# A change to a kernel

A Trainium2 kernel in Tile. Each change is traced through the code before it is run; then its result is given, and at the end why.

## The inputs

From the reference program:

~~~python
D_MODEL = 1024
BATCH = 1
SEQ = 512
DEPTH = 1
HEAD_DIM = 64
D_ATTN = D_MODEL // 2
D_RWKV = D_MODEL - D_ATTN
D_MIX = D_ATTN + D_RWKV
N_ATTN_HEADS = D_ATTN // HEAD_DIM
N_RWKV_HEADS = D_RWKV // HEAD_DIM
DILATED_BRANCHES = ((128, 1), (512, 4), (2048, 16))
Q_BLOCK = 128
LORA_DECAY = 32
LORA_AAA = 32
LORA_MV = 32
LORA_GATE = 96
D_FF = 4 * D_MODEL
NORM_EPS = 1e-6
GN_EPS = 64e-5
N_SHIFT = 3 * D_RWKV + LORA_DECAY + LORA_AAA + LORA_GATE
N_COLS_FIRST = 3 * D_ATTN + N_SHIFT
N_COLS_REST = N_COLS_FIRST + LORA_MV
N_ATTN_HEADS_2 = 8
ATTN_WIDTH = N_ATTN_HEADS_2 * HEAD_DIM
POOL_WIDTH = D_MODEL - ATTN_WIDTH
POOL_WINDOWS = (2, 4, 8, 16)
N_POOL_GROUPS = len(POOL_WINDOWS)
POOL_GROUP = POOL_WIDTH // N_POOL_GROUPS
IN_WIDTH = 3 * ATTN_WIDTH + POOL_WIDTH
MOBA_BLOCK = 256
MOBA_TOPK = 3
QUERY_CHUNK = 32
D_FF_2 = 4 * D_MODEL
EPS = 1e-6
_drawn_inputs = setup_inputs
def setup_inputs(seed=0):
    out = dict(first_inputs(seed))
    for name, value in second_inputs(seed + 1).items():
        if name != "x":
            out[name + "_2"] = value
    return out
def setup_inputs(seed=0):
    import zlib
    import numpy as np
    out = dict(_drawn_inputs(seed))
    spreads = {}
    factors = {'decay_up': 4.921,
     'aaa_a0': 3.62,
     'gn_w': 3.133,
     'gn_b': 8.0,
     'norm_mix_2': 7.107,
     'pool_scale_2': 21.851,
     'norm_mlp_2': 19.055,
     'norm_final_2': 7.401}
    for name, (base, spread) in spreads.items():
        noise = np.random.default_rng([zlib.crc32(name.encode()), seed]).standard_normal(out[name].shape)
        drawn = base * np.exp(spread * noise) if base else spread * noise
        out[name] = __import__('jax').numpy.asarray(drawn.astype(out[name].dtype))
    for name, factor in factors.items():
        out[name] = (out[name] * factor).astype(out[name].dtype)
    return out
~~~

## The kernel

This version passes the check below. Parts that the changes do not touch are left out, as marked.

~~~python
import math
from contextlib import ExitStack
import concourse.bass as bass
import concourse.tile as tile
from concourse import mybir
from concourse._compat import with_exitstack
from concourse.masks import make_identity
F32 = mybir.dt.float32
F32R = mybir.dt.float32r
BF = mybir.dt.bfloat16
I32 = mybir.dt.int32
AF = mybir.ActivationFunctionType
OP = mybir.AluOpType
AX = mybir.AxisListType
S, D, DA, DFF = 512, 1024, 512, 4096
NT = S // 128
KD = D // 128
H, HD = 8, 64
C = 64
NCH = S // C
# ... lines 21 to 23 left out
def kernel_body(
    ctx, tc, x, norm_mix_pre, norm_mix_post, norm_ffn_pre, norm_ffn_post, w_in_first, mu_shift,
    attn_out_gain, decay_w0, decay_up, aaa_a0, aaa_up, gate_up, k_k, k_a, r_k, gn_w, gn_b, w_out,
    w_ffn_up, w_ffn_down, norm_mix_2, w_in_2, w_pool_2, pool_scale_2, w_out_2, norm_mlp_2, w_up_2,
    w_down_2, norm_final_2, out, dbg=None,
):
    nc = tc.nc
    const = ctx.enter_context(tc.tile_pool(name="const", bufs=1))
    sb = ctx.enter_context(tc.tile_pool(name="sb", bufs=1))
# ... lines 33 to 41 stand in the diff
        return sb.tile([128, w], F32, tag="small", bufs=10, name=name)
    def tiny(name):
        return sb.tile([128, 2], F32, tag="tiny", bufs=16, name=name)
    def pt(shape, name):
        return ps.tile(shape, F32, tag="p", name=name)
    def dump(name, ap):
        if dbg is not None and name in dbg:
            nc.sync.dma_start(dbg[name], ap)
    clock = {"PE": 0.0, "V": 0.0, "A": 0.0, "G": 0.0, "D": 0.0}
    there = {}
    def at(x, eng=None):
# ... lines 53 to 56 left out
        t, by = there.get(x.tensor.name, (0.0, eng))
        return t + (0.06 if by == eng else 0.2)
    def ran(eng, dst, reads, cost, after=0.0):
# ... lines 60 to 65 left out
    class Engine:
        RATE = {"V": (0.07, 960), "A": (0.09, 1200), "G": (0.06, 460)}
        def __init__(self, eng, real):
            self.eng, self.real = eng, real
        def __getattr__(self, name):
            f = getattr(self.real, name)
            def call(*args, **kw):
# ... lines 73 to 75 left out
                fixed, rate = self.RATE[self.eng]
# ... lines 77 to 81 left out
    V, A, G = Engine("V", nc.vector), Engine("A", nc.scalar), Engine("G", nc.gpsimd)
    def dma(dst, src):
        ran("D", [dst], [src], math.prod(dst.shape) / 9e4, 2.0)
        nc.sync.dma_start(dst, src)
    queue, side = [], []
    owed = [0.0]
    def bg(*gens):
        queue.append([[g, 0.0] for g in gens])
    def fork(gen):
        if not queue:
            queue.append([])
        queue[0].append([gen, 0.0])
# ... lines 94 to 102 left out
        some = False
# ... lines 104 to 119 left out
    def alone(other=1.0):
        if not pull(2, other):
            t = [task[1] for task in (queue[0] if queue else []) + side[:1]]
            clock["PE"] = max(clock["PE"] + 0.05, min(t, default=0.0))
    def drain():
        while queue:
            alone(0.0)
    def mm(o, a, b, **kw):
        m, n = math.prod(a.shape[1:]), math.prod(b.shape[1:])
        cost = max(n, 128) / 2400 if a.dtype == F32R else max(0.022, (4 if a.shape[0] > 64 else 2) * n / 2400)
        ran("PE", [o], [a, b], cost)
        nc.tensor.matmul(o, a, b, **kw)
    def tr(o, a):
        ran("PE", [o], [a], 0.107)
        nc.tensor.transpose(o, a, ident)
# ... lines 135 to 138 left out
    def w_load():
        j = done["load"]
        if j < len(plan):
            src, shape = plan[j]
            r = sb.tile(shape, F32, tag="raw", bufs=RAW, name="raw")
# ... lines 144 to 146 left out
    def w_split():
        j = done["split"]
        if j < len(plan):
            shape = plan[j][1]
# ... lines 151 to 168 left out
    ATT_RW, RW_ATT = (0, 1, 2, 3, 4, 5, 6, 7), (4, 5, 6, 7, 0, 1, 2, 3)
    NA = 4
# ... lines 171 to 178 left out
        for ft in range(4):
# ... lines 180 to 182 left out
    def plan_out(w, *orders):
        for ks in orders:
            for k in ks:
                p_rows(w, k * 128, 128, 0, 1024)
    def plan_ffn(wu, wd):
        for half in range(2):
            if half == 0:
                for r in range(2):
                    for m in range(NA):
                        p_cols(wu, m * 128)
            for m in range(NA if half == 0 else 0, 16):
                p_cols(wu, half * 2048 + m * 128)
            for c in range(2):
# ... lines 196 to 202 stand in the diff
    for g in range(4):
        p_rows(w2, g * 256, 256, 1024, 512)
    for i in range(4):
        p_cols(w2, i * 128)
    for i in range(4):
        p_cols(w2, 1536 + i * 128)
    plan_out(w_out_2[0], RW_ATT, RW_ATT)
    plan_ffn(w_up_2[0], w_down_2[0])
    def mm3(o, lh, ll, rh, rl, first, last, rate=1, other=0.0):
        mm(o, lh, rh, start=first, stop=False)
        pull(rate, other)
        mm(o, lh, rl, start=False, stop=False)
        pull(rate, other)
        mm(o, ll, rh, start=False, stop=last)
        pull(rate, other)
    class Mixed:
# ... lines 219 to 222 left out
        def sl(self, q, t, part):
# ... lines 224 to 228 left out
    class Pair:
        def __init__(self, n, name):
            self.h, self.l = [], []
            for _ in range(n // 4):
                self.h.append(b8([128, 4, 512], F32R, name + "h"))
                self.l.append(b8([128, 4, 512], F32R, name + "l"))
        def sl(self, q, t, part):
            return (self.l if part else self.h)[q][:, :, t * 128:(t + 1) * 128]
        def hi(self, k, a=0, b=512):
            return self.h[k // 4][:, k % 4, a:b]
        def lo(self, k, a=0, b=512):
            return self.l[k // 4][:, k % 4, a:b]
# ... lines 241 to 246 left out
    def transpose_to(src, pair, q, t):
# ... lines 248 to 251 left out
        ho, lo = pair.sl(q, t, 0), pair.sl(q, t, 1)
        A.copy(ho, p)
        V.tensor_tensor(lo, p, ho.bitcast(F32), op=OP.subtract)
        yield
    def norm_T(src, gain, pair, t):
        h = t4([128, D], "hn")
        j = t2([128, D], "junk", BF)
        ss = small(1, "ss")
        A.activation(j, src, AF.Square, accum_out=ss)
        yield ss
        r = rstd_of(ss, 1, D, 1e-6)
# ... lines 263 to 281 stand in the diff
    def load_x(t):
        dma(xx[t], x[0, t * 128:(t + 1) * 128, :])
    grow = t4([1, D], "grow")
    dma(grow, norm_mix_pre[0:1])
    load_x(0)
    load_x(1)
    for t in range(2):
        w_load()
        load_x(2 + t)
    PW0, PA0, PKK, PKA, PRK, PMU, PML, PPS, NPR = 0, 4, 8, 12, 16, 20, 32, 34, 38
    prow = t2([NPR, 128], "prow")
    for r, src in ((PW0, decay_w0), (PA0, aaa_a0), (PKK, k_k), (PKA, k_a), (PPS, pool_scale_2)):
# ... lines 294 to 302 left out
    g1 = b8([128, D], F32, "g1")
# ... lines 304 to 312 left out
    ind2 = const.tile([128, 2], F32, name="ind2")
# ... lines 314 to 317 left out
        G.iota(d, pattern=[[-1, 512]], base=384, channel_multiplier=1, allow_small_or_imprecise_dtypes=True)
# ... lines 319 to 341 left out
        V.tensor_scalar(cnt, delta, 128.0, None, op0=OP.is_le)
# ... lines 343 to 350 left out
        V.tensor_scalar(m1, cnt, 0.0, BIG, op0=OP.is_equal, op1=OP.mult)
# ... lines 352 to 357 left out
        V.tensor_scalar(tmp, delta, 0.0, BIG, op0=OP.is_lt, op1=OP.mult)
# ... lines 359 to 361 left out
    def proj_feat(pair, a=0, b=512, rate=1, other=0.0, p=None):
        wh, wl = w_next()
        p = pt([128, 512], "pj") if p is None else p
        for k in range(KD):
            mm3(p[:, a:b], wh[:, k], wl[:, k], pair.hi(k, a, b), pair.lo(k, a, b), k == 0, k == KD - 1,
                rate, other / 3)
        return p
    def proj_tok(pair, rate=1):
        pv = [pt([128, 512], "pv") for _ in range(NT)]
        for g in range(4):
            wh, wl = w_next()
            for kk in range(2):
                k = 2 * g + kk
                for t in range(NT):
                    a, b_ = t * 128, (t + 1) * 128
# ... lines 377 to 379 left out
        for t in range(NT):
            (V.tensor_copy if t % 2 else A.copy)(dst[:, t, :], pv[t])
        return dst
    def proj_halves(pair, n, rate=1):
        ps_ = [pt([128, 512], "pj") for _ in range(n)]
        splitter[:] = [V]
        for a, b in ((0, 256), (256, 512)):
            for p in ps_:
                proj_feat(pair, a, b, rate, p=p)
            if a == 0:
                drain()
# ... lines 391 to 403 stand in the diff
    sxg = const.tile([128, 512], F32, name="sxg")
    bk = [b8([128, 2, 1024], F32, "bk") for _ in range(2)]
    xr = [b8([128, 2, 8, 2, 64], F32, "xr") for _ in range(2)]
# ... lines 407 to 412 stand in the diff
        s = t2([128, 512], "sh")
        G.memset(s[:, 0:1], 0.0)
# ... lines 415 to 421 stand in the diff
    splitter[:] = [G]
    w_split()
    def second_weight():
        yield hp.h[1]
        w_split()
    bg(g01[0], g01[1], second_weight())
    drain()
    splitter[:] = [V]
    bg(g01[2], g01[3])
    first = proj_halves(hp, NA)
    ups = t4([128, 2, 512], "ups")
    for r0, r1 in ((32, 64), (64, 128)):
# ... lines 434 to 441 left out
    ag = shift(first.pop(0), 13, "ag")
    A.activation(sxg, ag, AF.Sigmoid)
    for z in (tw, ag):
        for r0, r1 in ((32, 64), (64, 128)):
            G.memset(z[r0:r1], 0.0)
    def lora():
        for ft in range(4):
# ... lines 449 to 461 left out
    def turn(ft, v):
# ... lines 463 to 467 left out
        for q in range(2):
            for e in range(2):
                r0 = 64 * e
# ... lines 471 to 473 left out
    def heads(ft, k, r):
        b = bk[ft // 2][:, ft % 2]
        xa = xr[ft // 2][:, ft % 2]
        hd = b8([128, 4, 512], F32, "hd")
        P, Pi, km, aP = (hd[:, i] for i in range(4))
# ... lines 479 to 483 left out
        sq = t2([128, 512], "sq")
        A.activation(sq, k, AF.Square, scale=col(PKK + ft))
        V.scalar_tensor_tensor(km, km, 1.0, k, op0=OP.add, op1=OP.mult)
        yield
        A.activation(Pi, b[:, 512:1024], AF.Exp, scale=DECAY)
        yield hd
        G.tensor_copy(pcs[:, ft, :], ch(P)[:, :, C - 1])
        G.tensor_tensor(aP, b[:, 0:512], Pi, op=OP.mult)
        bb = b.rearrange("p (c s t) -> p c s t", s=4, t=C)
# ... lines 493 to 512 stand in the diff
        V.tensor_scalar(xa[:, :, 0, 0:1], ch(k)[:, :, 0:1], col(PKK + ft), None, op0=OP.mult)
        yield r
# ... lines 515 to 527 stand in the diff
            for c in range(4):
                tr(p[:, c, :], bp[:, 4 * q + c, :])
# ... lines 530 to 536 stand in the diff
    for ft in range(4):
        if first:
            z = [lambda p=p, i=i: shift(p, i * 4, "kr") for p, i in zip(first, (1, 0))]
# ... lines 540 to 546 stand in the diff
    for q in range(2):
        for c in range(4):
            r0 = 64 if c % 2 == 0 else 0
            G.memset(uv[q][r0:r0 + 64, c], 0.0)
    def attention(vt, mask, finish, lag=(2, 4)):
        units = [(ft, i, a) for ft in range(4) for i in range(NT) for a in range(2)]
        sc, pT, pvs, den, mxs = {}, {}, {}, {}, {}
        def scores(u):
            ft, i, a = units[u]
            n, r0 = (i + 1) * 128, a * 64
# ... lines 557 to 563 stand in the diff
                                   op0=OP.add, op1=OP.min, accum_out=mxs[ft, i][:, a:a + 1])
            A.activation(s[:, :n], s[:, :n], AF.Exp, bias=mxs[ft, i][:, a:a + 1], scale=-1.0,
                         accum_out=den[ft, i][:, a:a + 1])
            sc[u] = s
        def trans(u):
            ft, i, a = units[u]
            s = sc.pop(u)
            p = pt([128, 4, 128], "ptp")
            for j in range(i + 1):
                tr(p[:, j, :], s[:, j * 128:(j + 1) * 128])
            pT[u] = t2([128, 4, 128], "pT")
            (A.copy if a else V.tensor_copy)(pT[u][:, :i + 1], p[:, :i + 1])
        def values(u):
            ft, i, a = units[u]
            if a == 0:
                pvs[0] = pt([128, 2, 64], "pv")
            t, h = pT.pop(u), 2 * ft + a
            for j in range(i + 1):
                mm(pvs[0][:, a, :], t[:, j, :], vt[:, j, h * 64:h * 64 + 64], start=(j == 0), stop=(j == i))
# ... lines 583 to 589 stand in the diff
        def finishing():
            if fin and at(wait) <= clock["PE"]:
                wait[:] = [next(fin[0], 0)]
                if wait[0] == 0:
                    fin.pop(0)
        for u in range(len(units) + lag[1]):
            if u < len(units):
                while units[u][0] not in qk:
                    yield 0.2
                yield qk[units[u][0]]
# ... lines 600 to 604 left out
            if lag[1] <= u:
                yield pT[u - lag[1]]
                f = values(u - lag[1])
                if f is not None:
                    fin.append(f)
        while fin:
            yield wait[:]
            finishing()
    mx = Mixed()
# ... lines 614 to 637 stand in the diff
        yield src
        yield from transpose_to(src, mx, 0, i)
        mx.ready.add((0, i))
    om = []
# ... lines 642 to 647 stand in the diff
            for par in range(2):
                r0 = par * 64
                p = pt([128, 4, 128], "o")
                for ft in range(4):
                    mm(p[:, ft, :], bk[ft // 2][r0:r0 + 64, ft % 2, c * 128:(c + 1) * 128],
                       xr[ft // 2][r0:r0 + 64, ft % 2, c].rearrange("p a t -> p (a t)"), start=True, stop=True)
                u0 = (c % 2) * 8 + par * 4
                V.tensor_tensor(om[c // 2][:, u0:u0 + 4, :], p,
# ... lines 656 to 671 stand in the diff
        rd = small(32, "rd")
        V.reciprocal(rd, dd)
        V.tensor_copy(ti.rearrange("p a b -> p (a b)")[:, 0::33], rd)
        V.tensor_tensor(gin, gin, rd[:, None, :].to_broadcast([128, 32, 32]), op=OP.mult)
        yield gin
        for j in range(31):
            ni, ncol = 31 - j, j + 1
            o = t2([128, ni, ncol], "outer")
            V.tensor_tensor(o, gin[:, j, j + 1:, None].to_broadcast([128, ni, ncol]),
                            ti[:, j:j + 1, 0:ncol].to_broadcast([128, ni, ncol]), op=OP.mult)
# ... lines 682 to 690 left out
        for e in range(2):
            r0 = 64 * (1 - e)
            dma(t11[r0:r0 + 32], scr_t[e::2].rearrange("u i c -> i u c"))
        for par in range(2):
            G.memset(th[par * 64 + 32:par * 64 + 64, :, 0:32], 0.0)
            for b_ in range(2):
                r0 = par * 64 + b_ * 32
# ... lines 698 to 701 left out
        for e in range(2):
            r0 = 64 * (1 - e)
# ... lines 704 to 715 left out
        for e in range(2):
            p = pt([128, 16, 32], "f2")
            for ft in range(4):
                for cp in range(4):
                    for par in range(2):
                        q0 = par * 64 + 32
                        mm(p[par * 64:par * 64 + 32, ft * 4 + cp, :], fs[q0:q0 + 32, e, ft * 4 + cp, :],
                           th[q0:q0 + 32, ft * 8 + 2 * cp + e, 32:64], start=True, stop=True)
                yield
            for par in range(2):
                q0 = par * 64
                V.tensor_scalar(th[q0:q0 + 32].rearrange("p (i e) t -> p i e t", e=2)[:, :, e, 32:64],
                                p[q0:q0 + 32], -1.0, None, op0=OP.mult)
# ... lines 729 to 740 stand in the diff
                for c in range(2):
                    sl = slice(c * 512, c * 512 + 512)
                    mm3(pj[t][c], mx.hi(k, a, b_), mx.lo(k, a, b_), wh[:, 0, sl], wl[:, 0, sl],
                        k == ks[0], k == ks[-1], rate[0], rate[1] / 3)
        return pj
    bg(chunk_products())
# ... lines 747 to 760 stand in the diff
            yield 0.3
        b = t4([128, 2, 512], "bvq")
        bv = b[:, 0].rearrange("p (f a v) -> p f a v", f=4, a=2)
        for ee in range(2):
            r0 = 64 * ee
            c = 2 * t + ee
            G.tensor_tensor(
                bv[r0:r0 + 64].rearrange("p f a v -> p a f v"), uv[c // 4][r0:r0 + 64, c % 4],
# ... lines 769 to 779 stand in the diff
        def bc(ap):
            return ap[:, :, None].to_broadcast([128, 8, 64])
        while t not in bvq:
            yield 0.3
        bvf, sq = bvq[t]
        yield yt
        mean = small(8, "mean")
        V.tensor_reduce(mean, y, axis=AX.X, op=OP.add)
        V.tensor_scalar(mean, mean, 1.0 / HD, None, op0=OP.mult)
        yield mean
        V.tensor_tensor(y, y, bc(mean), op=OP.subtract)
        yield yt
        j = sq.rearrange("p (h v) -> p h v", v=64)
        A.activation(j, y, AF.Square)
        yield j
        var = small(8, "var")
        V.tensor_reduce(var, j, axis=AX.X, op=OP.add)
        rs = rstd_of(var, 8, HD, 64e-5)
# ... lines 798 to 808 stand in the diff
        yield yt
        if t % 2 == 0:
            mx.alloc(1, t // 2)
        yield from transpose_to(yf, mx, 1, t)
        mx.ready.add((1, t))
    gp = {}
    def rows(par):
        return slice(par * 64, par * 64 + 64)
    def keys_values(c):
        gp[c] = pt([128, 4, 64], "gp")
        for ft in range(4):
# ... lines 820 to 826 stand in the diff
        keys_values(0)
        for c in range(NCH):
            q, cc, e = c // 4, c % 4, c % 2
            chunk_of[0] = c
            if e == 0:
                fork(bonus(c // 2))
# ... lines 833 to 874 left out
            for ft in range(4):
                for par in range(2):
                    mm(yp[rows(par), ft], unit(ft, par, c)[:, 64:128], uv[q][:, cc, par, ft, :],
                       start=(ft == 0 and c == 0), stop=True, skip_group_check=True)
            if e == 0:
                yt = t2([128, 4, 2, 64], "yt")
            for par in range(2):
                A.copy(yt[e * 64:e * 64 + 64, :, par], yp[rows(par)])
            yield
            if e == 1:
# ... lines 885 to 900 stand in the diff
        V.tensor_tensor(s1, ss[:, 0:1], ss[:, 1:2], op=OP.add)
        r = rstd_of(s1, 1, D, 1e-6)
        yield r, g
        for c in range(2):
            sl = slice(c * 512, c * 512 + 512)
            V.scalar_tensor_tensor(xx[t][:, sl], g[:, sl], r, xx[t][:, sl], op0=OP.mult, op1=OP.add)
            yield
        yield xx[t]
    def in_mx(q, ts):
        return all((q, t) in mx.ready for t in ts)
    bg(chain())
# ... lines 912 to 936 stand in the diff
                yield p
                r = t2([128, 512], "relu")
                A.activation(r, p, AF.Relu)
                yield r
                V.tensor_tensor(r, r, r, op=OP.mult)
                A.copy(f.hi(m), r)
                yield f.hi(m)
                V.tensor_tensor(f.lo(m), r, f.hi(m).bitcast(F32), op=OP.subtract)
        for half in range(2):
            f = Pair(16, "f")
            ready = proj_halves(pair, NA) if half == 0 else []
            drain()
# ... lines 949 to 951 left out
            drain()
            for c in range(2):
# ... lines 954 to 965 left out
                for ts in (((0, 1), (2, 3)) if half and c else ((0, 1, 2, 3),)):
                    po = {t: pt([128, 512], "pd") for t in ts}
                    for g in range(8):
                        wh, wl = w_next()
                        ks = [(2 * g + kk, kk, t) for kk in range(2) for t in ts]
                        if g == 7:
                            ks.sort(key=lambda x: x[2])
                        for k, kk, t in ks:
                            a, b = t * 128, (t + 1) * 128
                            mm3(po[t], f.hi(k, a, b), f.lo(k, a, b), wh[:, kk], wl[:, kk], k == 0, k == 15)
                            if half and k == 15:
                                fork(end(t, po[t], c))
                    if not half:
                        for t in ts:
                            for _ in end(t, po[t], c):
                                pass
    def before1():
        gains["h"] = Pair(8, "h")
    sums = {}
    def early1(t):
        sums[t] = sb.tile([128, 2], F32, tag="sums", bufs=4, name="sums")
        j = t2([128, 512], "junk", BF)
# ... lines 988 to 1013 stand in the diff
    icnt = const.tile([128, 16], F32, name="icnt")
    def masks2():
        delta = t2([128, 512], "delta")
        delta_to(delta)
        V.tensor_scalar(m1, delta, 0.0, BIG * 100, op0=OP.is_lt, op1=OP.mult)
# ... lines 1019 to 1021 left out
        for h in range(H):
            A.activation(ams[h // 4][:, h % 4, :], m1, AF.Copy, scale=2.0 ** (-(h + 1)))
            yield m1
        dma(wp, w_pool_2[0].rearrange("g c d -> c g d"))
        G.iota(icnt, pattern=[[1, 16]], base=1, channel_multiplier=0, allow_small_or_imprecise_dtypes=True)
# ... lines 1027 to 1030 left out
    drain()
    mx = Mixed()
    for r in range(2):
        mx.alloc(1, r)
    def pool(gi, p):
# ... lines 1036 to 1051 left out
        V.tensor_tensor(m, m, u, op=OP.subtract)
        yield m
        p = pt([128, 512], "pool")
        mm(p, wp[:, gi, :], m, start=True, stop=True)
        yield p
        y = t2([128, 512], "py")
        A.activation(y, p, AF.Identity, scale=col(PPS + gi))
        yield y
        for r in range(2):
            sl = slice(r * 256, r * 256 + 256)
            hi, lo = (mx.p[1, r][:, part, gi] for part in range(2))
            A.copy(hi, y[:, sl])
# ... lines 1064 to 1075 stand in the diff
        return all((q, t) in mx.ready for t in (range(4) if q else ts))
    gl2, gains["e"] = two_gains(norm_mlp_2[0], norm_final_2)
    hp = Pair(8, "h")
    def fin_out2(t, pj):
        for c in range(2):
            sl = slice(c * 512, c * 512 + 512)
            V.tensor_tensor(xx[t][:, sl], pj[c], xx[t][:, sl], op=OP.add)
            yield xx[t]
        dump("x3_%d" % t, xx[t])
        yield from norm_T(xx[t], gl2, hp, t)
    for r in range(2):
        pj = out_pass(r, RW_ATT, (1, RS2), in_mx2)
        drain()
        bg(*[fin_out2(t, pj[t]) for t in pj])
    def early2(t):
        sums[t] = sb.tile([128, 2], F32, tag="sums", bufs=4, name="sums")
        j = t2([128, 512], "junk", BF)
        A.activation(j, xx[t][:, 0:512], AF.Square, accum_out=sums[t][:, 0:1])
        yield
    def fin_ffn2(t):
        o = t4([128, D], "fin")
        j = t2([128, 512], "junk", BF)
        A.activation(j, xx[t][:, 512:1024], AF.Square, accum_out=sums[t][:, 1:2])
        yield sums[t]
        s1 = small(1, "s1")
        V.tensor_tensor(s1, sums[t][:, 0:1], sums[t][:, 1:2], op=OP.add)
        r = rstd_of(s1, 1, D, 1e-6)
# ... lines 1103 to 1109 stand in the diff
    drain()
_INS = ['x', 'norm_mix_pre', 'norm_mix_post', 'norm_ffn_pre', 'norm_ffn_post', 'w_in_first', 'mu_shift',
        'attn_out_gain', 'decay_w0', 'decay_up', 'aaa_a0', 'aaa_up', 'gate_up', 'k_k', 'k_a', 'r_k', 'gn_w',
        'gn_b', 'w_out', 'w_ffn_up', 'w_ffn_down', 'norm_mix_2', 'w_in_2', 'w_pool_2', 'pool_scale_2',
        'w_out_2', 'norm_mlp_2', 'w_up_2', 'w_down_2', 'norm_final_2']
_OUTS = [((1, 512, 1024), 'float32')]
def kernel(**inputs):
# ... lines 1117 to 1123 left out
    for name in _INS:
        a = _np.ascontiguousarray(inputs[name])
        arrays[f"in_{name}_dram"] = a
        args.append(nc.dram_tensor(f"in_{name}_dram", a.shape, _mybir.dt.from_np(a.dtype), kind="ExternalInput").ap())
    for i, (shape, dtype) in enumerate(_OUTS):
        dt = _mybir.dt.from_np(_np.dtype(dtype))
        args.append(nc.dram_tensor(f"out_{i}_dram", shape, dt, kind="ExternalOutput").ap())
# ... lines 1131 to 1135 left out
~~~

## The check

Each version is built for the chip and then run in the instruction-level simulator with its race detector on. The run must end, and the outputs must be finite and agree with the reference within bounds. A version can fail by a data race, a semaphore race, a deadlock, NaN or inf, wrong values, a read of memory that it has not written, or a refusal by the build. The simulator fills memory that was never written with NaN and refuses most reads of bytes that still belong to an earlier tile. Tile gives a tile its slot at its first write; tiles of one tag take their slots in the order in which the code first writes them, while other ready work may be reordered; a deadlock over slots is found when the kernel is built.

## Change 1, to the kernel above

~~~diff
--- before.py
+++ after.py
@@ -33,9 +33,9 @@
     ps = ctx.enter_context(tc.tile_pool(name="ps", bufs=8, space=bass.MemoryType.PSUM))
     ctx.enter_context(tc.manual_schedule())
     def b8(shape, dt, name):
-        return sb.tile(shape, dt, tag="b8", bufs=17, name=name)
+        return sb.tile(shape, dt, tag="b8", bufs=16, name=name)
     def t2(shape, name, dt=F32):
-        return sb.tile(shape, dt, tag="t2", bufs=12, name=name)
+        return sb.tile(shape, dt, tag="t2", bufs=16, name=name)
     def t4(shape, name):
         return sb.tile(shape, F32, tag="t4", bufs=2, name=name)
     def small(w, name):
@@ -196,7 +196,7 @@
                 for r in range(2 if half and c else 1):
                     for g in range(8):
                         p_rows(wd, half * 2048 + g * 256, 256, c * 512, 512)
-    plan_out(w_out[0], RW_ATT, ATT_RW)
+    plan_out(w_out[0], ATT_RW, ATT_RW)
     plan_ffn(w_ffn_up[0], w_ffn_down[0])
     for i in (0, 1, 2, 3, 0, 1, 2, 3):
         p_cols(w2, 512 + i * 128)
@@ -263,19 +263,23 @@
         yield r
         for q in range(2):
             sl = slice(q * 512, q * 512 + 512)
-            V.scalar_tensor_tensor(h[:, sl], src[:, sl], r, gain[:, sl], op0=OP.mult, op1=OP.mult)
+            V.scalar_tensor_tensor(h[:, sl], src[:, sl], r, gain[q], op0=OP.mult, op1=OP.mult)
         yield h
         for q in range(2):
             yield from transpose_to(h[:, q * 512:(q + 1) * 512], pair, q, t)
     def bcast(src, dst):
         dma(dst, src.partition_broadcast(128))
         return dst
-    def two_gains(a, b=None):
+    def two_gains(a, b):
         g = b8([128, 2, D], F32, "gains")
         bcast(a, g[:, 0])
-        if b is not None:
-            bcast(b, g[:, 1])
-        return g[:, 0], g[:, 1]
+        bcast(b, g[:, 1])
+        return [[g[:, i, c * 512:c * 512 + 512] for c in range(2)] for i in range(2)]
+    def gain_of(a):
+        g = [t2([128, 512], "gain") for _ in range(2)]
+        for c in range(2):
+            bcast(a[c * 512:c * 512 + 512], g[c])
+        return g
     hp = Pair(8, "h")
     xres = [b8([128, 2, 1024], F32, "xres") for _ in range(2)]
     xx = [xres[t // 2][:, t % 2] for t in range(NT)]
@@ -391,13 +395,11 @@
         splitter[:] = [V]
         return ps_
     def proj_qk(pair, ft, rate=1, other=0.0):
-        if ft % 2 == 0:
-            qks.append(b8([128, 4, 512], F32, "qk"))
-        z = qks[ft // 2][:, (ft % 2) * 2:(ft % 2) * 2 + 2]
-        A.activation(z[:, 0], proj_feat(pair, rate=rate, other=other), AF.Copy, scale=-0.125)
-        A.copy(z[:, 1], proj_feat(pair, rate=rate, other=other))
-        qk[ft] = z
-    qks, qk = [], {}
+        q, k = t2([128, 512], "q"), t2([128, 512], "k")
+        A.activation(q, proj_feat(pair, rate=rate, other=other), AF.Copy, scale=-0.125)
+        A.copy(k, proj_feat(pair, rate=rate, other=other))
+        qk[ft] = q, k
+    qk = {}
     scanm = t2([128, 512], "scanm")
     G.memset(scanm, 1.0)
     G.memset(scanm.rearrange("p (c t) -> p c t", t=C)[:, :, 0:1], 0.0)
@@ -407,6 +409,7 @@
     bkt = [b8([128, 4, 4, 128], F32, "bkt") for _ in range(2)]
     pcs = const.tile([128, 4, 8], F32, name="pcs")
     bss = const.tile([128, 4, 8], F32, name="bss")
+    nn = const.tile([128, 8, 4], F32, name="nn")
     def ch(ap):
         return ap.rearrange("p (c t) -> p c t", t=C)
     def shift(p, i, name):
@@ -415,7 +418,7 @@
         A.activation(s[:, 1:512], p[:, 0:511], AF.Identity, scale=col(PMU + i))
         V.scalar_tensor_tensor(s, p, omu[:, i:i + 1], s, op0=OP.mult, op1=OP.add)
         return s
-    g01 = [norm_T(xx[t], g1, hp, t) for t in range(NT)]
+    g01 = [norm_T(xx[t], [g1[:, 0:512], g1[:, 512:1024]], hp, t) for t in range(NT)]
     for _ in range(2):
         for g in g01[:2]:
             next(g)
@@ -493,20 +496,17 @@
         yield hd, sq
         V.tensor_tensor(bb[:, :, 0::3], km.rearrange("p (c s t) -> p c s t", s=2, t=C),
                         Pi.rearrange("p (c s t) -> p c s t", s=2, t=C), op=OP.mult)
-        n2p = pt([2, 512], "n2p")
-        mm(n2p, ind2, sq, start=True, stop=True)
+        sums_ = pt([128, 4, 4], "bsp")
+        for t in range(NT):
+            mm(sums_[:, t, 2:4], sq[:, t * 128:(t + 1) * 128], ind2, start=True, stop=True)
         yield hd
         V.scalar_tensor_tensor(b.rearrange("p (c s) -> p c s", s=256)[:, :, 64:192],
                                k.rearrange("p (c s) -> p c s", s=128), col(PKK + ft),
                                aP.rearrange("p (c s) -> p c s", s=128), op0=OP.mult, op1=OP.mult)
-        yield b, n2p
+        yield b
         bp = t4([128, 8, 128], "bp")
         G.tensor_tensor(bp, b.rearrange("p (c s) -> p c s", s=128),
                         pcs[:, ft, :, None].to_broadcast([128, 8, 128]), op=OP.mult)
-        n2s = aP
-        V.tensor_scalar(n2s[0:2], n2p, 1e-24, None, op0=OP.max)
-        for b_ in range(2):
-            dma(scr_n[b_, ft::4], n2s[0:2].rearrange("h (c b s) -> h c b s", b=2, s=32)[:, :, b_])
         yield
         V.scalar_tensor_tensor(xa[:, :, 0, 1:C], ch(k)[:, :, 1:C], col(PKK + ft), ch(P)[:, :, 0:C - 1],
                                op0=OP.mult, op1=OP.mult)
@@ -515,13 +515,13 @@
         rk = sq
         V.scalar_tensor_tensor(rk, r, col(PRK + ft), km, op0=OP.mult, op1=OP.mult)
         yield
-        V.tensor_tensor(xa[:, :, 1, :], ch(r), ch(P), op=OP.mult)
+        G.tensor_tensor(xa[:, :, 1, :], ch(r), ch(P), op=OP.mult)
         yield rk
-        p = pt([128, 4, 2], "bsp")
         for t in range(NT):
-            mm(p[:, t, :], rk[:, t * 128:(t + 1) * 128], ind2, start=True, stop=True)
-        yield p
-        V.tensor_copy(bss[:, :, 2 * ft:2 * ft + 2], p)
+            mm(sums_[:, t, 0:2], rk[:, t * 128:(t + 1) * 128], ind2, start=True, stop=True)
+        yield sums_
+        V.tensor_copy(bss[:, :, 2 * ft:2 * ft + 2], sums_[:, :, 0:2])
+        V.tensor_copy(nn[:, ft::4, :], sums_[:, :, 2:4].rearrange("p t a -> p a t"))
         for q in range(2):
             yield bp
             p = pt([128, 4, 128], "bt")
@@ -530,7 +530,7 @@
             yield p
             A.copy(bkt[q][:, :, ft, :], p)
     scr_n = nc.dram_tensor("scr_n", (2, 8, 8, 32), F32, kind="Internal").ap()
-    scr_g = nc.dram_tensor("scr_g", (2, 64, 32, 32), F32, kind="Internal").ap()
+    scr_g = nc.dram_tensor("scr_g", (64, 64, 64), F32, kind="Internal").ap()
     scr_t = nc.dram_tensor("scr_t", (64, 32, 32), F32, kind="Internal").ap()
     scr_q = nc.dram_tensor("scr_q", (2, 64, 32, 32), F32, kind="Internal").ap()
     bg(lora())
@@ -540,7 +540,7 @@
             first = []
         else:
             z = [shift(proj_feat(hp), i * 4 + ft, "kr") for i in (1, 0)]
-        bg(heads(ft, *z))
+        (fork if ft % 2 else bg)(heads(ft, *z))
         if ft == 0:
             fork(consts)
     uv = [b8([128, 4, 2, 4, 64], F32, "uv") for _ in range(2)]
@@ -557,7 +557,7 @@
             if a == 0:
                 den[ft, i], mxs[ft, i] = tiny("den"), tiny("max")
             p = pt([128, 512], "sc")
-            mm(p[:, :n], qk[ft][r0:r0 + 64, 0, i * 128:i * 128 + 128], qk[ft][r0:r0 + 64, 1, 0:n],
+            mm(p[:, :n], qk[ft][0][r0:r0 + 64, i * 128:i * 128 + 128], qk[ft][1][r0:r0 + 64, 0:n],
                start=True, stop=True)
             s = t2([128, 512], "s")
             V.tensor_tensor_reduce(s[:, :n], p[:, :n], mask(2 * ft + a)[:, 512 - n:], 1.0, 3.0e38,
@@ -583,7 +583,7 @@
             if a == 1:
                 rden = tiny("rden")
                 V.reciprocal(rden, den.pop((ft, i)))
-                o = qk[ft][:, 0, i * 128:(i + 1) * 128].rearrange("p (a v) -> p a v", a=2)
+                o = qk[ft][0][:, i * 128:(i + 1) * 128].rearrange("p (a v) -> p a v", a=2)
                 V.tensor_tensor(o, pvs.pop(0), rden[:, :, None].to_broadcast([128, 2, 64]), op=OP.mult)
                 return finish(i) if ft == 3 else None
         fin, wait = [], []
@@ -614,24 +614,23 @@
     def fin1(i):
         sl = slice(i * 128, (i + 1) * 128)
         o = t2([128, 4, 128], "o2")
-        ss = small(2, "ss")
-        for q in range(2):
-            A.activation(o[:, 2 * q:2 * q + 2], qks[q][:, 0::2, sl], AF.Square, accum_out=ss[:, q:q + 1])
+        ss = small(4, "ss")
+        for k in range(4):
+            A.activation(o[:, k], qk[k][0][:, sl], AF.Square, accum_out=ss[:, k:k + 1])
         yield ss
         s1 = small(1, "s1")
-        V.tensor_tensor(s1, ss[:, 0:1], ss[:, 1:2], op=OP.add)
+        V.tensor_reduce(s1, ss, axis=AX.X, op=OP.add)
         r = rstd_of(s1, 1, 512, 1e-6)
         yield r
-        for q in range(2):
-            V.scalar_tensor_tensor(o[:, 2 * q:2 * q + 2], qks[q][:, 0::2, sl], r,
-                                   ag1.rearrange("p (f v) -> p f v", f=4)[:, 2 * q:2 * q + 2],
+        for k in range(4):
+            V.scalar_tensor_tensor(o[:, k], qk[k][0][:, sl], r, vecs["ag"][:, k * 128:(k + 1) * 128],
                                    op0=OP.mult, op1=OP.mult)
         of = o.rearrange("p f v -> p (f v)")
         dump("at%d" % i, of)
         yield o
         yield from turned(i, [o[:, k] for k in range(4)])
     def fin2(i):
-        yield from turned(i, [qk[k][:, 0, i * 128:(i + 1) * 128] for k in range(4)])
+        yield from turned(i, [qk[k][0][:, i * 128:(i + 1) * 128] for k in range(4)])
     def turned(i, src):
         if i % 2 == 0:
             mx.alloc(0, i // 2)
@@ -642,6 +641,13 @@
     def unit(ft, par, c):
         return om[c // 2][:, (c % 2) * 8 + par * 4 + ft, :]
     def chunk_products():
+        p = pt([32, 128], "n2")
+        tr(p, nn.rearrange("p h t -> p (h t)"))
+        n2 = t2([32, 128], "n2s")
+        V.tensor_scalar(n2, p, 1e-24, None, op0=OP.max)
+        for b_ in range(2):
+            dma(scr_n[b_].rearrange("h (t c) s -> (h t) c s", c=2),
+                n2.rearrange("p (c b s) -> p c b s", c=2, b=2)[:, :, b_])
         for c in range(NCH):
             if c % 2 == 0:
                 om.append(b8([128, 16, 128], F32, "om"))
@@ -656,16 +662,16 @@
                                 masko[:, None, :].to_broadcast([128, 4, 128]), op=OP.mult)
                 yield
             rb = 64 * (1 - c % 2)
-            for b_ in range(2):
-                r0 = rb + 32 * b_
-                dma(scr_g[b_, c:64:8].rearrange("u s t -> s u t"),
-                                  om[c // 2][r0:r0 + 32, (c % 2) * 8:(c % 2) * 8 + 8, b_ * 32:b_ * 32 + 32])
+            dma(scr_g[c:64:8].rearrange("u s t -> s u t"),
+                om[c // 2][rb:rb + 64, (c % 2) * 8:(c % 2) * 8 + 8, 0:64])
         dump("om", om[0])
     def inverse():
         dd = small(32, "dd")
         dma(dd, scr_n.rearrange("b h c s -> (b h c) s"))
         gin = t4([128, 32, 32], "gin")
-        dma(gin, scr_g.rearrange("b u s t -> (b u) s t"))
+        for b_ in range(2):
+            r0 = 32 * b_
+            dma(gin[64 * b_:64 * b_ + 64], scr_g[:, r0:r0 + 32, r0:r0 + 32])
         ti = t4([128, 32, 32], "ti")
         G.memset(ti, 0.0)
         yield dd, gin
@@ -729,12 +735,14 @@
             yield
         dump("th", th)
     ths = []
-    def out_pass(r, ks, rate, ready):
+    def out_pass(r, ks, rate, ready, mid=lambda: None):
         ts = (2 * r, 2 * r + 1)
         pj = {t: [pt([128, 512], "po") for _ in range(2)] for t in ts}
         for k in ks:
             while not ready(k // 4, ts):
                 alone()
+            if k == ks[4]:
+                mid()
             wh, wl = w_next()
             for t in ts:
                 a, b_ = t * 128, (t + 1) * 128
@@ -747,14 +755,17 @@
     bg(inverse())
     for ft in range(4):
         fork(turn(ft, shift(proj_feat(hp), 8 + ft, "v")))
-    ag1, gnw, gnb, gup = (t2([128, 512], "vec") for _ in range(4))
-    for g_, src in ((ag1, attn_out_gain), (gnw, gn_w), (gnb, gn_b)):
-        bcast(src[0], g_)
-    G.memset(gup[0:32], 0.0)
-    dma(gup[32:128], gate_up[0])
     splitter[:] = [G]
     vt = proj_tok(hp)
     splitter[:] = [V]
+    vecs = {}
+    def load_vec():
+        vec = b8([128, 4, 512], F32, "vec")
+        for i, (name, src) in enumerate((("ag", attn_out_gain), ("gw", gn_w), ("gb", gn_b))):
+            vecs[name] = bcast(src[0], vec[:, i])
+        vecs["gu"] = vec[:, 3]
+        G.memset(vec[0:32, 3], 0.0)
+        dma(vec[32:128, 3], gate_up[0])
     bvq = {}
     def bonus(t):
         while t > 1 and (1, t - 2) not in mx.ready:
@@ -769,11 +780,13 @@
                 bss[r0:r0 + 64, t].rearrange("p (f a) -> p a f", a=2)[:, :, :, None].to_broadcast([64, 2, 4, 64]),
                 op=OP.mult)
             yield b
-        G.tensor_tensor(b[:, 0], b[:, 0], gnb, op=OP.add)
+        while not vecs:
+            yield 0.3
+        G.tensor_tensor(b[:, 0], b[:, 0], vecs["gb"], op=OP.add)
         bvq[t] = b[:, 0], b[:, 1]
         yield
     def group_norm(t, yt):
-        while t and (1, t - 1) not in mx.ready or chunk_of[0] < 4:
+        while t and (1, t - 1) not in mx.ready or chunk_of[0] < 4 and side:
             yield 0.3
         y = yt.rearrange("p f a v -> p (f a) v")
         yf = yt.rearrange("p f a v -> p (f a v)")
@@ -798,11 +811,11 @@
         yield rs
         V.tensor_tensor(y, y, bc(rs), op=OP.mult)
         yield yt
-        V.tensor_tensor(yf, yf, gnw, op=OP.mult)
+        V.tensor_tensor(yf, yf, vecs["gw"], op=OP.mult)
         yield yt, bvf
         V.tensor_tensor(yf, yf, bvf, op=OP.add)
         p = pt([128, 512], "gate")
-        mm(p, sxg[:, t * 128:(t + 1) * 128], gup, start=True, stop=True)
+        mm(p, sxg[:, t * 128:(t + 1) * 128], vecs["gu"], start=True, stop=True)
         yield yt, p
         V.tensor_tensor(yf, yf, p, op=OP.mult)
         dump("rw%d" % t, yf)
@@ -820,7 +833,7 @@
             for par in range(2):
                 mm(gp[c][rows(par), ft], unit(ft, par, c)[:, 0:64], uv[c // 4][:, c % 4, par, ft, :],
                    start=(ft == 0), stop=(c == 0), skip_group_check=True)
-    SR = 1.6
+    SR = 3.0
     chunk_of = [-1]
     def chain():
         th, st, yt = ths[0], None, None
@@ -885,16 +898,6 @@
                 dump("y%d" % (c // 2), yt)
                 fork(group_norm(c // 2, yt))
         chunk_of[0] = NCH
-    def add_normed(t, src, gain):
-        ss = small(2, "ss")
-        j = t2([128, D], "junk", BF)
-        g = t4([128, D], "gained")
-        for c in range(2):
-            sl = slice(c * 512, c * 512 + 512)
-            A.activation(j[:, sl], src[c], AF.Square, accum_out=ss[:, c:c + 1])
-            V.tensor_tensor(g[:, sl], src[c], gain[:, sl], op=OP.mult)
-            yield
-        yield from add_scaled(t, ss, g)
     def add_scaled(t, ss, g):
         yield ss
         s1 = small(1, "s1")
@@ -912,25 +915,44 @@
     side.append([attention(vt, lambda h: m1, fin1), 0.0])
     for ft in range(4):
         proj_qk(hp, ft, 1, SR)
+    load_vec()
     gains = {}
-    xres = [b8([128, 2, 1024], F32, "xres") for _ in range(2)]
-    xx = [xres[t // 2][:, t % 2] for t in range(NT)]
-    for t in range(NT):
-        load_x(t)
-    gpost, gains["f"] = two_gains(norm_mix_post[0], norm_ffn_pre[0])
-    while chunk_of[0] < NCH:
-        alone()
-    pj = out_pass(0, RW_ATT, (1, 1.0), in_mx)
-    drain()
-    hp = Pair(8, "h")
-    def fin_out1(t, pj):
-        yield from add_normed(t, pj, gpost)
+    def add_b(t, g, ss):
+        yield from add_scaled(t, ss, g)
         dump("x1_%d" % t, xx[t])
         yield from norm_T(xx[t], gains["f"], hp, t)
-    bg(*[fin_out1(t, pj[t]) for t in pj])
-    pj = out_pass(1, ATT_RW, (1, 0.0), in_mx)
+    def taken(pj):
+        g = b8([128, 2, D], F32, "gained")
+        j = t2([128, D], "junk", BF)
+        todo = []
+        for t in pj:
+            ss = small(2, "ss")
+            for c in range(2):
+                sl = slice(c * 512, c * 512 + 512)
+                A.activation(j[:, sl], pj[t][c], AF.Square, accum_out=ss[:, c:c + 1])
+                V.tensor_tensor(g[:, t % 2, sl], pj[t][c], gains["o"][c], op=OP.mult)
+            todo.append((t, g[:, t % 2], ss))
+        return todo
+    def mid0():
+        nonlocal xres, xx
+        xres = [b8([128, 2, 1024], F32, "xres") for _ in range(2)]
+        xx = [xres[t // 2][:, t % 2] for t in range(NT)]
+        for t in range(NT):
+            load_x(t)
+        gains["o"], gains["f"] = two_gains(norm_mix_post[0], norm_ffn_pre[0])
+    def mid1():
+        nonlocal hp
+        while chunk_of[0] < NCH:
+            alone()
+        hp = Pair(8, "h")
+        for a in todo:
+            fork(add_b(*a))
+    while side:
+        alone(2.0)
+    todo = taken(out_pass(0, ATT_RW, (1, 0.0), in_mx, mid0))
+    todo = taken(out_pass(1, ATT_RW, (1, 0.0), in_mx, mid1))
     drain()
-    bg(*[fin_out1(t, pj[t]) for t in pj])
+    bg(*[add_b(*a) for a in todo])
     def ffn(pair, acc, first, before, early, finish, rate=1):
         def squares(jobs, f):
             for m, p in jobs:
@@ -988,26 +1010,26 @@
         o = acc[t][:, 0:512]
         A.activation(j, o, AF.Square, accum_out=sums[t][:, 0:1])
         yield j
-        V.tensor_tensor(o, o, gains["p"][:, 0:512], op=OP.mult)
+        V.tensor_tensor(o, o, gains["p"][0], op=OP.mult)
         yield
     def fin_ffn1(t):
         j = t2([128, 512], "junk", BF)
         o = acc[t][:, 512:1024]
         A.activation(j, o, AF.Square, accum_out=sums[t][:, 1:2])
         yield j
-        V.tensor_tensor(o, o, gains["p"][:, 512:1024], op=OP.mult)
+        V.tensor_tensor(o, o, gains["p"][1], op=OP.mult)
         yield from add_scaled(t, sums[t], acc[t])
         dump("x2_%d" % t, xx[t])
         yield from norm_T(xx[t], gains["m"], gains["h"], t)
     accs = [b8([128, 2, 1024], F32, "acc") for _ in range(2)]
     acc = [accs[t // 2][:, t % 2] for t in range(NT)]
-    gains["p"], gains["m"] = two_gains(norm_ffn_post[0], norm_mix_2[0])
+    gains["p"], gains["m"] = gain_of(norm_ffn_post[0]), gain_of(norm_mix_2[0])
     ffn(hp, acc, True, before1, early1, fin_ffn1)
     hp = gains["h"]
-    qks, qk = [b8([128, 4, 512], F32, "qk") for _ in range(2)], {}
-    first = proj_halves(hp, NA)
-    for i, p in enumerate(first):
-        A.copy(qks[i // 2][:, (i % 2) * 2 + 1, :], p)
+    qk = {}
+    for ft, p in enumerate(proj_halves(hp, NA)):
+        qk[ft] = t2([128, 512], "q"), t2([128, 512], "k")
+        A.copy(qk[ft][1], p)
     drain()
     ams = [b8([128, 4, 512], F32, "am") for _ in range(2)]
     wp = t2([128, 4, 128], "wp")
@@ -1064,12 +1086,12 @@
             V.tensor_tensor(lo, y[:, sl], hi.bitcast(F32), op=OP.subtract)
             yield
         mx.ready.add((1, gi))
+    keys, qk = qk, {}
     side.append([attention(vt, lambda h: ams[h // 4][:, h % 4, :], fin2), 0.0])
     RS2 = 1.2
     for ft in range(4):
-        z = qks[ft // 2][:, (ft % 2) * 2:(ft % 2) * 2 + 2]
-        A.activation(z[:, 0], proj_feat(hp, other=RS2), AF.Copy, scale=-0.125)
-        qk[ft] = z
+        A.activation(keys[ft][0], proj_feat(hp, other=RS2), AF.Copy, scale=-0.125)
+        qk[ft] = keys[ft]
     for gi in range(4):
         fork(pool(gi, proj_feat(hp, other=RS2)))
     def in_mx2(q, ts):
@@ -1103,7 +1125,7 @@
         yield r
         for c in range(2):
             sl = slice(c * 512, c * 512 + 512)
-            V.scalar_tensor_tensor(o[:, sl], xx[t][:, sl], r, gains["e"][:, sl], op0=OP.mult, op1=OP.mult)
+            V.scalar_tensor_tensor(o[:, sl], xx[t][:, sl], r, gains["e"][c], op0=OP.mult, op1=OP.mult)
             dma(out[0, t * 128:(t + 1) * 128, sl], o[:, sl])
             yield
     ffn(hp, xx, False, lambda: None, early2, fin_ffn2)
~~~

### Trace

1. The diff, hunk by hunk.
 - Tags: `b8` 17 to 16 slots, `t2` 12 to 16.
 - `plan_out(w_out[0], ...)`: first order becomes ATT_RW.
 - `norm_T` takes `gain[q]`. `two_gains` returns lists of halves. `gain_of` adds two `t2` tiles.
 - `proj_qk`: q and k become two `t2` tiles, replacing a shared `b8`. Scores, values, fin1 and fin2 are re-indexed.
 - `nn` [128,8,4] is a new const. `g01` passes halves of `g1`.
 - `heads`: norms come from `sums_[:, t, 2:4]`, sharing a bank with the bonus sums. The n2 DMA is removed. One `xa` product moves to G.
 - `scr_g` becomes (64,64,64). Odd heads are forked.
 - `chunk_products` transposes `nn`, fills `scr_n`, and writes `scr_g` with one DMA per chunk. `inverse` reads two blocks.
 - `out_pass` gains `mid`. `load_vec` replaces four `t2` vectors with one `b8`. `bonus` and `group_norm` waits change. `SR` becomes 3.0.
 - The out passes are rebuilt with `taken`, `add_b`, `mid0`, `mid1`. Phase 2 keeps keys and queries in `t2`.

2. Space. A `b8` tile is [128,4,512] fp32, 8192 bytes per partition; a `t2` tile is 2048. The change is -8192 + 4*2048 = 0. Only `nn` is added, at 8*4*4 = 128 bytes. The other totals are left out; growth is those 128 bytes.

3. The norm path. `mm(sums_[:, t, 2:4], sq[:, t * 128:(t + 1) * 128], ind2)` gives [128 tokens, 2]. `nn[:, ft::4, :]` selects heads ft and ft+4; the source "p t a -> p a t" is [128,2,4]. For ft=3 these are rows 3 and 7. All eight heads are filled across ft=0..3. The transpose of [128,32] gives [32,128] with row h*4+t. In `scr_n[b_]` the strides are h 256 and t 64, so (h t) merges, and both sides are [32,2,32]. Token t*128+c*64+b*32+s lands at block 2t+c, as the old "(c b s)" did. Indices agree.

4. Does sharing the `sums_` bank lose the norms? The later `sums_[:, t, 0:2]` matmuls start fresh groups in that bank. The Trainium skill's PSUM page states that `first_mm` clears bits, not data, over the zero region. Every group here is one matmul with `stop=True`, so nothing accumulates afterwards and columns 2:4 survive. `rk = sq` is overwritten only after the sq matmuls in trace order, a dependency Tile tracks.

5. Are all `nn` columns written before the transpose? `bg(chunk_products())` is a new group at the end of the queue, while `fork` adds to the first group. heads(1) and heads(3) therefore belong to groups ahead of it, and the final copies into `nn` are traced first.

6. Can heads(1), forked while `lora` is still in `queue[0]`, read `bk` before lora writes ft=1? Its fork follows two `proj_feat` calls of 24 matmuls at 512/2400 = 0.21, about 10 units on the code's clock, during which lora is pulled. Lora's inner lines and `pull` are left out, so the exact trip is not visible. heads(3) comes another 20 later. The printed lines show no early read, but this stays a small risk. With two heads at once, `bp` uses both `t4` slots; a third would need heads(0) still unfinished 20 units on.

7. The G product: `G.tensor_tensor(xa[:, :, 1, :], ch(r), ch(P), ...)`. r is the `t2` result of `shift`, P a slice of `hd`, and the output is `xr`. All are in SBUF, so the rule that GPSIMD has no PSUM access is kept.

8. `scr_g`. The write is [64,8,64] from `om[rb:rb+64, 8 units, 0:64]`, and `scr_g[c:64:8]` has eight rows u*8+c. The read for b=1 takes `[:, 32:64, 32:64]`, the old second diagonal block. `gin[0:64]` and `gin[64:128]` match the old "(b u)". Each `om` tile's full row range is written by the masked copy first. Writes precede reads because `inverse` is queued after.

9. `vecs`. `fin1` reads `vecs["ag"]`, reached only for ft==3, which needs `qk[3]`, set in the last line of the last `proj_qk`; no pull stands between that and `load_vec()`. `bonus` waits with `while not vecs`, and `group_norm` waits on `bvq[t]`, which follows it. `gu` is complete: rows 0:32 by memset, 32:128 by DMA. Closed.

10. Does `while side: alone(2.0)` end? The pop is left out, but phase 2 appends another generator to `side`, and `alone` looks only at `side[:1]`. Phase 2 could not run unless the finished one were removed. Attention itself needs vt, qk and `vecs`, all present.

11. `b8` slots. Before `load_vec` the new code holds two fewer tiles (no qk) on one fewer slot. After the last `proj_qk` the four `hp` tiles go. At `mid0`, in_mx has demanded (1,0) and (1,1), so chunks 0 to 3 are traced and om[0], om[1], bkt[0], uv[0] have had their uses. Counting generously: xr 2, bkt 1, uv 1, om 2, th 1 (its tag unseen), vec 1, Mixed 4, xres 2, gains 1 = 15; `gained` makes 16. It fits. `mid1` waits for chunk 8 before `hp`: Mixed 4, xres 2, gains 1, gained 2, hp 4, vec 1 = 14. First ffn: hp 4, xres 2, f 8, acc 2 = 16, exactly, since its gains are now in `t2`. The first half-projection's `drain()` finishes `add_b` before f is written.

12. `t2` slots. Phase 1: q and k reach 8, leaving 8, what 12 minus four vectors left before; keys leave as their scores end. Phase 2: q 4, wp 1, about three `s` and three `pT` make 11, plus remaining keys, leaving five less those for `pool`. Pool's inner temporaries are left out, but pool starts after four query projections, when early keys have been scored. Waiting for a slot alone is not a cycle.

13. PSUM. Pass 0 now holds four `po` banks while the chain runs, leaving four. Earlier the chain shared with proj, sc, ptp and pv, also about four. `while side` empties attention before the pass, so the pressure is similar.

14. Python scope and order. `nonlocal xres, xx` and `hp` name locals of `tile_hybrid_blocks_kernel`. `mid1` reads the outer `todo`, bound by pass 0 before pass 1 begins. `gains["o"]` is loaded in `mid0` before `taken`. `plan_out` with ATT_RW twice matches the two `out_pass` calls. `keys, qk = qk, {}` keeps attention waiting until each query is written. The `fin2` and `early` paths have no remaining use of `qks` or `gpost` in print.

15. Weighing. No printed line yields a wrong index, unwritten read or illegal operand. The riskiest new use is `gained` at slot 16 beside the running chain, closed by the `ready` test that puts chunks 0 to 3 in the past. Deadlock over slots, in phase 2's `t2` or the chain's banks, is the leading remaining risk. The forecast is a pass.

Verdict before the run: it passes the check (chance of passing: 68 in 100).

### Result

The version passed the check.

## Why change 1 passed

A near version deadlocked:

~~~text
DeadlockException: Deadlock detected!
Tile qk_1640 (needed by I-1774, InstActivation from kernel.py::80) is waiting for a slot of tag 'b8' of pool 'sb' (bufs=17); all of that tag's slots are held by bkt_121, bkt_122, hh_66, hh_68, hl_67, hl_69, om_1180, om_1211, om_1242, om_1273, qk_1397, th_1749, uv_817, uv_818, vt_1392, xr_119, xr_120.
Tile raw_1889 (needed by I-1890, InstDMACopy from kernel.py::85) is waiting for a slot of tag 'raw' (without tag= or offset=, a tile's tag is its name) of pool 'sb' (bufs=3); all of that tag's slots are held by raw_1587, raw_1645, raw_1779.
[cut]
~~~

From that version to this one (the hunks that bear on the fault; 15 others are left out):

~~~diff
--- before.py
+++ after.py
@@ -34,7 +34,7 @@
     ctx.enter_context(tc.manual_schedule())
     def b8(shape, dt, name):
-        return sb.tile(shape, dt, tag="b8", bufs=17, name=name)
+        return sb.tile(shape, dt, tag="b8", bufs=16, name=name)
     def t2(shape, name, dt=F32):
-        return sb.tile(shape, dt, tag="t2", bufs=12, name=name)
+        return sb.tile(shape, dt, tag="t2", bufs=16, name=name)
     def t4(shape, name):
         return sb.tile(shape, F32, tag="t4", bufs=2, name=name)
@@ -392,11 +396,9 @@
         return ps_
     def proj_qk(pair, ft, rate=1, other=0.0):
-        if ft % 2 == 0:
-            qks.append(b8([128, 4, 512], F32, "qk"))
-        z = qks[ft // 2][:, (ft % 2) * 2:(ft % 2) * 2 + 2]
-        A.activation(z[:, 0], proj_feat(pair, rate=rate, other=other), AF.Copy, scale=-0.125)
-        A.copy(z[:, 1], proj_feat(pair, rate=rate, other=other))
-        qk[ft] = z
-    qks, qk = [], {}
+        q, k = t2([128, 512], "q"), t2([128, 512], "k")
+        A.activation(q, proj_feat(pair, rate=rate, other=other), AF.Copy, scale=-0.125)
+        A.copy(k, proj_feat(pair, rate=rate, other=other))
+        qk[ft] = q, k
+    qk = {}
     scanm = t2([128, 512], "scanm")
     G.memset(scanm, 1.0)
@@ -755,12 +756,15 @@
     for ft in range(4):
         fork(turn(ft, shift(proj_feat(hp), 8 + ft, "v")))
-    ag1, gnw, gnb, gup = (t2([128, 512], "vec") for _ in range(4))
-    for g_, src in ((ag1, attn_out_gain), (gnw, gn_w), (gnb, gn_b)):
-        bcast(src[0], g_)
-    G.memset(gup[0:32], 0.0)
-    dma(gup[32:128], gate_up[0])
     splitter[:] = [G]
     vt = proj_tok(hp)
     splitter[:] = [V]
+    vecs = {}
+    def load_vec():
+        vec = b8([128, 4, 512], F32, "vec")
+        for i, (name, src) in enumerate((("ag", attn_out_gain), ("gw", gn_w), ("gb", gn_b))):
+            vecs[name] = bcast(src[0], vec[:, i])
+        vecs["gu"] = vec[:, 3]
+        G.memset(vec[0:32, 3], 0.0)
+        dma(vec[32:128, 3], gate_up[0])
     bvq = {}
     def bonus(t):
@@ -910,4 +916,5 @@
     for ft in range(4):
         proj_qk(hp, ft, 1, SR)
+    load_vec()
     gains = {}
     def add_b(t, g, ss):
~~~

The tightest place is tag `b8` while the four `proj_qk(hp, ft, 1, SR)` calls run beside the chain. The near version's message lists all 17 slots as held: bkt 2, hh 2, hl 2, om 4, qk 1, th 1, uv 2, vt 1, xr 2. The second `qk` was an eighteenth. It was needed by an ACT instruction. The `hh` and `hl` tiles could not go, because projections still to come read them; that the other holders waited on work traced later is likely, since the message is cut.

In this version `q, k = t2([128, 512], "q"), t2([128, 512], "k")` takes both `qk` tiles out of `b8`. The other 16 holders then fit `bufs=16` exactly, with none spare. The new `b8` tile `vec` does not break this, because `load_vec()` stands after the last `proj_qk`, the last printed reader of the old `hp`, so four slots can return for it.

The space comes from the same trade: one 8192-byte `b8` slot becomes four 2048-byte `t2` slots. In phase 1 the eight q and k tiles leave eight `t2` slots, as the four old vectors did out of 12. The deciding rule, from the message and the code, is that a first write waits until a slot of its tag is free. The simulator run settles nothing about the chip.

The trace in hindsight. The forecast was right. Step 11 decided it: "holds two fewer tiles (no qk) on one fewer slot" is the relation that turns the near version's 18 into 16. It did not list those holders, so it missed that the tag is full there, and step 15 ranked `gained` as riskiest instead. The sums of 15, 14 and 16, the 11 in step 12 and the strides 256 and 64 recount. Steps 6, 10, 12 and 13 leaned on the left-out `pull`, the pop of `side` and pool's temporaries; the pass settles those doubts about early reads and slot deadlock for this build.

To carry over. When a change moves tiles between slot tags beside concurrent work, list every live holder of the tag at the next first write, and check that any holder which must go first has its last reader written before that point.
